# A change to a kernel

A Trainium2 kernel in raw Bass. Each change is traced through the code before it is run; then its result is given, and at the end why.

## The inputs

From the reference program:

~~~python
D_MODEL = 1024
BATCH = 1
SEQ = 256
DEPTH = 2
CONV_WIDTH = D_MODEL
CONV_K = 3
POOL_WIDTH = D_MODEL
POOL_GROUPS = 4
POOL_WINDOWS = (2, 4, 8, 16)
N_HEADS = 16
N_KV_HEADS = 4
HEAD_DIM = D_MODEL // N_HEADS
WINDOW = 128
BLOCK = 128
N_BUCKETS = 32
MAX_DISTANCE = 128
N_BRANCHES = 3
D_FF = -(-8 * D_MODEL // (3 * 256)) * 256
EPS = 1e-6
NEG_INF = -1e30
Q_WIDTH = N_HEADS * HEAD_DIM
KV_WIDTH = N_KV_HEADS * HEAD_DIM
IN_SIZES = (CONV_WIDTH, CONV_WIDTH, CONV_WIDTH, POOL_WIDTH, Q_WIDTH, KV_WIDTH, KV_WIDTH,
            D_MODEL, D_MODEL, D_MODEL)
IN_TOTAL = sum(IN_SIZES)
DEPTH_2 = 1
HG_HEADS = 4
HG_HD = 128
HG_WIDTH = HG_HEADS * HG_HD
HG_CHUNK = 64
NSA_HEADS = 8
NSA_KV_HEADS = 2
NSA_HD = 64
NSA_GROUP = NSA_HEADS // NSA_KV_HEADS
NSA_WIDTH = NSA_HEADS * NSA_HD
NSA_KV_WIDTH = NSA_KV_HEADS * NSA_HD
N_BRANCH = 3
CMP_BLOCK = 32
CMP_STRIDE = 16
CMP_HIDDEN = 256
SLC_BLOCK = 64
SLC_TOPK = 16
SLC_Q_CHUNK = 64
WIN = 512
WIN_Q_BLOCK = 128
ROPE_DIM = NSA_HD // 4
def setup_inputs(seed=0):
    out = dict(first_inputs(seed))
    for name, value in second_inputs(seed + 1).items():
        if name != "x":
            out[name + "_2"] = value
    return out
def setup_inputs(seed=0):
    import zlib
    import numpy as np
    out = dict(_drawn_inputs(seed))
    spreads = {}
    factors = {'pool_scale': 4.122,
     'attn_sink': 27.697,
     'g_ffn': 2.9,
     'g_final': 2.683,
     'norm1_g_2': 6.708,
     'hg_norm_g_2': 21.408,
     'q_norm_g_2': 91.269,
     'k_norm_g_2': 29.9,
     'pe_cmp_2': 200.0,
     'norm2_g_2': 19.899,
     'conv_b_2': 20.029}
    for name, (base, spread) in spreads.items():
        noise = np.random.default_rng([zlib.crc32(name.encode()), seed]).standard_normal(out[name].shape)
        drawn = base * np.exp(spread * noise) if base else spread * noise
        out[name] = __import__('jax').numpy.asarray(drawn.astype(out[name].dtype))
    for name, factor in factors.items():
        out[name] = (out[name] * factor).astype(out[name].dtype)
    return out
~~~

## The kernel

This version passes the check below. Parts that the changes do not touch are left out, as marked.

~~~python
from contextlib import ExitStack
import math
import numpy as np
import concourse.bass as bass
from concourse import mybir
F32 = mybir.dt.float32
F32R = mybir.dt.float32r
I32 = mybir.dt.int32
ALU = mybir.AluOpType
ACT = mybir.ActivationFunctionType
AX = mybir.AxisListType
P = 128
T = 256
NT = T // P
D = 1024
KT = D // P
L = 2
H1, KV1, HD = 16, 4, 64
PAIRS1 = H1 // 2
UNITS1 = PAIRS1 * NT
# ... lines 21 to 26 stand in the diff
EPS = 1e-6
NEG = -1e30
CHUNK = 2048
RING = 4
F_MIN = 2.0 ** -63
ROUND = 1.5 * 2.0 ** 23
TWO_PI = (6.28125, float(np.float32(1.934051513671875e-3)), 2 * math.pi - 6.28125 - 1.934051513671875e-3)
PI_LOW = 3.1415925
HG = 4
H2 = 8
NCMP = (T - 32) // 16 + 1
UNITS2 = 3 * (H2 // 2)
LEVELS = [1, 2, 4, 8, 16, 32, 64]
PADW = 16
PW = T + 2 * PADW
LAYER_JOBS = (
    [("v", 0), ("k", 0)] + [("q", j) for j in range(4)] + [("kd", 0), ("kd", 1)]
    + [(n, j) for j in range(4) for n in ("c", "x", "b")]
    + [(n, j) for j in range(4) for n in ("ga", "wa")]
# ... lines 46 to 52 left out
JOB = {job: k for k, job in enumerate(LAYER_JOBS)}
ACT_JOBS = [x for x in LAYER_JOBS if x[0] in ("k", "v", "c", "u", "ga", "gp", "gt")]
DVE_JOBS = [x for x in LAYER_JOBS if x[0] in ("q", "kd", "x", "b", "wa", "wp", "wt", "gate", "up")]
ATT_STEPS = UNITS1 + 3
ATT_EARLY = [JOB["c", 0] + i for i in (2, 3, 5, 6, 8, 9, 11)] + [JOB["ga", 0] + i for i in range(7)]
ATT_LAYER = ([{k: i for i, k in enumerate(ATT_EARLY + [JOB["gp", j] for j in range(4)] + [JOB["wp", 3]])}]
             + [{k: i for i, k in enumerate([JOB["c", 0]] + ATT_EARLY + [JOB["gp", j] for j in range(4)])}] * (L - 1))
# ... lines 60 to 62 left out
ADA_AT = {k: a for a, k in enumerate([JOB["gt", j] for j in range(4)] + list(range(JOB["gate", 1], NJOBS)))}
assert len(ADA_AT) == ADA_L
GATES = [("ga", j) for j in range(4)] + [("gp", j) for j in range(4)] + [("gt", j) for j in range(4)] \
    + [("gate", j) for j in range(FJ)]
def ffn_order(first, second):
    out = []
    for j in range(FJ):
        out += [(first, j), (second, j)]
        if 0 < j < FJ - HELD:
            out.append(("down", j - 1))
    return out + [("down", j) for j in range(FJ - 1 - HELD, FJ)]
def layer_stream(l):
    ffn = ffn_order("gate", "up")[1:]
    cut = ffn.index(("down", 4)) + 1
    ahead = (l + 1, "v", 0) if l + 1 < L else (L, "nq", 0)
    second = [] if l + 1 < L else [(L, "nq", 1)]
    later = ffn.index(("down", 5)) + 1
    return [(l, *c) for c in (
        [("v", 0)] * (l == 0) + [("k", 0)] + [("q", j) for j in range(4)]
        + [(n, j) for j in range(4) for n in ("c", "x", "b")]
        + [(n, j) for j in range(4) for n in ("ga", "wa")]
# ... lines 84 to 88 left out
STREAM = [x for l in range(L) for x in layer_stream(l)] + [(L, *c) for c in (
# ... lines 90 to 93 left out
    + ffn_order("fa", "fv"))]
# ... lines 95 to 98 left out
AHEAD = [(l, "gate", 0) for l in range(L)] + [(l, "v", 0) for l in range(1, L)] + [(L, "nq", 0), (L, "nq", 1), (L, "out", 3), (L, "fa", 0)]
# ... lines 100 to 104 left out
BLOCK2_JOBS = (
# ... lines 106 to 108 left out
    + [(n, j) for j in range(FJ) for n in ("fa", "fv")]
# ... lines 110 to 112 left out
HG_STEPS = 2 + len(LEVELS)
NQ, NK = H2, 6
# ... lines 115 to 129 left out
def kernel_body(nc, x_in, stream, ada, params, consts, masks, positions, rel_bias,
                      onehot, inv_count, sink, bias_rows, rows_in, c_in, norm_rows, out):
    with ExitStack() as ctx:
        def sb(name, shape, dt=F32):
            return ctx.enter_context(nc.sbuf_tensor(name, shape, dt))
        def sem(name):
            return ctx.enter_context(nc.semaphore(name))
# ... lines 137 to 156 left out
        sinks = sb("sinks", [P, L * H1])
        invc = sb("invc", [P, 4 * 16])
        rel_bias_sb = sb("rel_bias_sb", [33, H1])
# ... lines 160 to 170 left out
        q_first = nc.alloc_sbuf_tensor_at("q_first", [P, H1 // 2, T], F32R, offset=arena_at + 4 * Q_FIRST)
        q_last = nc.alloc_sbuf_tensor_at("q_last", [P, H1 // 2, T], F32R, offset=arena_at + 4 * Q_LAST)
# ... lines 173 to 191 left out
        bias_t = one(H1, 3 * P)
        ao_first = one(PAIRS1 // 2, T)
        ao_last = one(H1 // 2, T)
# ... lines 195 to 211 left out
        def q_heads(j, odd):
            a = 4 * j % (H1 // 2) + odd
            return (q_first if j < 2 else q_last), slice(HD * odd, HD * (odd + 1)), \
                slice(HD * (1 - odd), HD * (2 - odd)), slice(a, a + 3, 2)
# ... lines 216 to 266 left out
        fy = arena[:, 8 * HG * T:8 * HG * T + 6 * T].rearrange("p (a b c) -> p a b c", a=3, b=2)
# ... lines 268 to 274 left out
        beside = {"gate": feed.rearrange("p a k t -> p a (k t)"),
                  "v": v_beside[:, :, :], "nq": nq_beside[:, :, :],
                  "out": nq_beside[:, :, :], "fa": fa_beside[:, :, :]}
# ... lines 278 to 285 left out
        bias_dram = nc.dram_tensor("bias_by_distance", (H1 * SHIFTS * (SKEW + 1),), F32, kind="Internal").ap()
# ... lines 287 to 293 left out
        def stat(u, row, groups):
            return st[:, u % 2, 4 * row:4 * row + groups]
# ... lines 296 to 301 left out
            at, w = PARAMS[name]
            return prm[:, at + a:at + (w if n is None else a + n)]
        def cc(name, a=0, n=None):
            at, w = CONSTS[name]
            return cst[:, at + a:at + (w if n is None else a + n)]
        ident = cc("ident")
        def layer_params(l):
            return prmc("layer", 48 * l, 8), prmc("layer", 48 * l + 8, 8), prmc("layer", 48 * l + 16, 8), \
                prmc("layer", 48 * l + 24, 24)
        w_loaded = [sem(f"w_loaded{i}") for i in range(RING)]
        small_loaded = sem("small_loaded")
        tables_in = sem("tables_in")
        bias_loaded = sem("bias_loaded")
        x_loaded = [sem("x_loaded0"), sem("x_loaded1")]
        block2_loaded = sem("block2_loaded")
        first_loaded = sem("first_loaded")
        first_tables = sem("first_tables")
        ada_loaded = [sem("ada_loaded0"), sem("ada_loaded1")]
        bias_psum = sem("bias_psum")
        bias_sb = sem("bias_sb")
        bias_out = sem("bias_out")
        bias_in = sem("bias_in")
        c_loaded = sem("c_loaded")
        c_sig = sem("c_sig")
        row_loaded = sem("row_loaded")
        mod_ready = sem("mod_ready")
        mod_out = sem("mod_out")
        x_ready = sem("x_ready")
        sq_ready = sem("sq_ready")
        var_ready = sem("var_ready")
        xs_ready = sem("xs_ready")
        x_turned = sem("x_turned")
        std_ready = sem("std_ready")
        h_ready = sem("h_ready")
        tile_done = sem("tile_done")
        tile_turned = sem("tile_turned")
        tile_high = sem("tile_high")
        tile_ready = sem("tile_ready")
        tok_ready = sem("tok_ready")
        tok_turned = sem("tok_turned")
        gain_in = sem("gain_in")
        xg_ready = sem("xg_ready")
        x_scaled = sem("x_scaled")
# ... lines 345 to 351 left out
        job_done = sem("job_done")
# ... lines 353 to 365 left out
        down_used = sem("down_used")
# ... lines 367 to 440 left out
        fa_read = sem("fa_read")
# ... lines 442 to 444 left out
        fsig = sem("fsig")
# ... lines 446 to 455 left out
        def release2(job):
            n, j = job
            if n in ("fa", "fv"):
                return fa_read, 2 * j + (n == "fv") + 1
            return act_evac, L * len(ACT_JOBS) + EVACUATED.index(job) + 1
        def chunk_read(x):
            l, n, j = x
            if n == "down":
                return down_used, l * FJ + j + 1
            k = (JOB["wp", 3] if n == "wp" else JOB[n, j]) if l < L else BJ[n, j]
            return job_done, l * NJOBS + k + 1
        def loaded(x):
            return w_loaded[AT[x] % RING], (AT[x] // RING + 1) * 16
        row_bank = [[JOB["wt", 2 * n + i] % 4 for i in range(NT)] for n in range(2)]
        def x_quarter(q):
            return x[:, q[0], q[1] * 2 * T:(q[1] + 1) * 2 * T]
        def reader_of_gate(i, l):
            n, j = GATES[i]
            if n == "ga":
# ... lines 475 to 480 left out
        FFN_BANK = {"gate": 2, "up": 0, "fa": 0, "fv": 2}
# ... lines 482 to 507 left out
                for s in range(RING):
                    src = stream[it * RING + s]
                    sp.wait_ge(wl_ready, it * (2 * RING) + 2 * (s + 1 - RING))
                    sp.dma_start(ring[:, s, :], src).then_inc(w_loaded[s], 16)
            for g in range(looped, NCHUNKS):
                sp.wait_ge(wl_ready, 2 * (g - RING + 1))
                if STREAM[g - RING] in UNSPLIT:
                    sp.wait_ge(cmp_used, UNSPLIT.index(STREAM[g - RING]) // 2 + 1)
                sp.dma_start(ring[:, g % RING, :], stream[g]).then_inc(w_loaded[g % RING], 16)
            for i, q in enumerate(QUARTERS["rows"]):
                sp.wait_ge(out_ready, i + 1)
                sp.dma_start(out[q[0] * P:(q[0] + 1) * P, q[1] * 2 * T:(q[1] + 1) * 2 * T], x_quarter(q)) \
                    .then_inc(out_done, 16)
            sp.wait_ge(out_done, 64)
        @block.gpsimd
        def _(pool):
            pool.wait_ge(bias_sb, 1)
            by_distance = S1.rearrange("p u h s -> p (u h s)")[0:H1, 0:SKEW]
# ... lines 526 to 537 stand in the diff
                pool.dma_start(dst, src).then_inc(block2_loaded, 16)
            pool.wait_ge(c_sig, 2)
            pool.dma_start(gain[:, :], norm_rows[0].partition_broadcast(P)).then_inc(gain_in, 16)
            row_at = {10: 1, ADA_L + 2: 2, ADA_L + 10: 3}
            for a in range(NADA):
                if a in row_at:
                    i = row_at[a]
                    pool.wait_ge(xs_ready, 4 * i + 4)
                    pool.dma_start(gain[:, :], norm_rows[i].partition_broadcast(P)).then_inc(gain_in, 16)
                if a % ADA_L == 0:
                    pool.wait_ge(s_done, (a // ADA_L + 1) * UNITS1)
                if a >= 2:
                    pool.wait_ge(ada_summed, a - 1)
                pool.dma_start(ada_ring[:, a % 2, :], ada[a]).then_inc(ada_loaded[a % 2], 16)
            pool.wait_ge(x_ready, 8 * L + 4)
            for a in (SC, hid4, V4, kcmp):
                pool.memset(a, 0.0).then_inc(zeroed, 1)
            pool.wait_ge(job_done, L * NJOBS + BJ["nq", 1] + 1)
# ... lines 556 to 567 left out
        def _(pe):
# ... lines 569 to 591 left out
            def product(out_, a, b, first, last):
                pe.matmul(out_, a[0], b[0], start=first, stop=False)
                pe.matmul(out_, a[0], b[1], start=False, stop=False)
                return pe.matmul(out_, a[1], b[0], start=False, stop=last)
            def project(b, c, rhs, ready={}, at=0, kts=KT, parts=(0, 1)):
                w = [chunk(c, T, part) for part in range(2)]
                to, cols = ([a(m) for m in range(2)] for a in (lambda m: bank[b][:, m * T:(m + 1) * T],
                                                               lambda m: slice(m * P, (m + 1) * P)))
# ... lines 600 to 641 left out
            def tile_lows(b, c, at, last):
                w = chunk(c, T, 1)
                for m in range(2):
                    for k in range(KT):
                        if m == 0 and k % 4 == 0:
                            split_wait(c, k // 4)
                        mm = pe.matmul(bank[b + m][:, T + at.start:T + at.stop], w[:, k, m * P:(m + 1) * P], h[:, 0, k, at],
                                       start=False, stop=last and k == KT - 1)
                return mm
            def project_rows(c, lhs, half, banks, ready={}, parts=(0, 1), ks=range(4)):
                k0 = 4 * half
                w = [chunk(c, 2 * T, part) for part in range(2)]
                for i in parts:
                    at = slice(i * P, (i + 1) * P)
                    for k in ks:
# ... lines 657 to 663 left out
                for i in parts:
                    at = slice(i * P, (i + 1) * P)
                    for k in ks:
# ... lines 667 to 670 left out
                return mm
            def pairs_of(semaphore, base):
                return {2 * j: (semaphore, base + j + 1) for j in range(KT // 2)}
            def project_tokens(b, c, parts=(0, 1), kts=range(KT), ready={}):
                w = [chunk(c, T, part) for part in range(2)]
                for m in parts:
                    to, at = bank[b][:, m * T:(m + 1) * T], slice(m * P, (m + 1) * P)
                    for k in kts:
                        if m == 0 and k % 4 == 0:
                            high_wait(c, k // 4)
                        if (m, k) in ready:
                            pe.wait_ge(*ready[m, k])
                        for part in range(2):
                            pe.matmul(to, h[:, part, k, at], w[0][:, k, :], start=k + part == 0, stop=False)
                    for k in kts:
                        if m == 0 and k % 4 == 0:
                            split_wait(c, k // 4)
                        mm = pe.matmul(to, h[:, 0, k, at], w[1][:, k, :], start=False, stop=k == KT - 1)
# ... lines 689 to 695 stand in the diff
                        at = slice(i * P, (i + 1) * P)
                        for k in ks:
                            if i == 0 and 0 in halves_:
                                (split_wait if which else high_wait)(c, k)
                            place = 2 * (j % FEED) + k
                            for n in halves_:
                                cols = slice(n * 2 * T, (n + 1) * 2 * T)
                                for part in range(1 if which else 2):
# ... lines 704 to 711 stand in the diff
                project_tokens(bs[0], (l, *first), (0,), ready=rows_in_)
                project_tokens(bs[1], (l, *second), (0,), range(4))
                turn_tile(t + 1, 1, turned)
                project_tokens(bs[1], (l, *second), (0,), range(4, KT))
                project_tokens(bs[0], (l, *first), (1,), ready=rows_in_).then_inc(job_done, 1)
                project_tokens(bs[1], (l, *second), (1,)).then_inc(job_done, 1)
            def turn_pairs(b, source):
                for m in range(2):
                    for i in range(NT):
                        mm = pe.transpose(bank[b][:, m * T + i * P:m * T + (i + 1) * P], source(m, i), ident)
                return mm
            pe.wait_ge(bias_loaded, 48)
            pe.matmul(bank[4][0:H1, :], rel_bias_sb[:, :], onehot_sb, start=True, stop=True).then_inc(bias_psum, 1)
            for l in range(L):
                def scores(i):
                    p, n = divmod(i, NT)
                    if i == 0:
                        pe.wait_ge(dve_evac, l * len(DVE_JOBS) + dve_count(("kd", 1)))
                    if i >= 1:
                        pe.wait_ge(s_read, l * UNITS1 + i)
                    for hh in range(2):
                        head = 2 * p + hh
                        q_ = (q_first if head < H1 // 2 else q_last)[:, head % (H1 // 2), n * P:(n + 1) * P]
# ... lines 735 to 759 left out
                for k, (name, j) in enumerate(LAYER_JOBS):
# ... lines 761 to 796 left out
                    elif name == "wo":
                        project_rows(c, h, 1, row_bank[1], parts=(1,), ks=(0, 1))
                        turn_tile(2 * l + 1, 0, (4, 5))
                        mm = project_rows(c, h, 1, row_bank[1], parts=(1,), ks=(2, 3))
# ... lines 801 to 805 left out
                    elif (name, j) == ("gate", 1):
                        project_both(FFN_BANK[name], c, (0,))
                        pe.wait_ge(tok_ready, l + 1)
                        turn_pairs(JOB["up", 0] % 4, lambda m, i: tmp[:, i, m * P:(m + 1) * P]).then_inc(tok_turned, 1)
# ... lines 810 to 814 left out
                    mm.then_inc(job_done, 1)
                    if name == "up" and j < FJ - HELD:
                        pe.wait_ge(act_ready, l * FJ + j)
                        down((l, "down", j - 1), j - 1).then_inc(down_used, 1)
# ... lines 819 to 826 left out
                for j in range(FJ - 1 - HELD, FJ - 2):
                    pe.wait_ge(act_ready, l * FJ + j + 1)
                    down((l, "down", j), j).then_inc(down_used, 1)
                pe.wait_ge(act_ready, l * FJ + FJ - 1)
                down((l, "down", FJ - 2), FJ - 2, (0,))
                pe.wait_ge(act_ready, l * FJ + FJ)
                if l == L - 1:
                    for a in range(2):
                        down((l, "down", FJ - 1), FJ - 1, (0,), halves_=(a,)).then_inc(quarter_done, 1)
                    for a in range(2):
                        mm = down((l, "down", FJ - 2), FJ - 2, (1,), halves_=(a,))
                        if a == 1:
                            mm.then_inc(down_used, 1)
                            turn_tile(2 * L, 0, (4, 5))
                        mm = down((l, "down", FJ - 1), FJ - 1, (1,), halves_=(a,))
                        mm.then_inc(quarter_done if a == 0 else down_used, 1)
                    continue
                down((l, "down", FJ - 1), FJ - 1, (0,)).then_inc(tile_done, 1)
                down((l, "down", FJ - 2), FJ - 2, (1,)).then_inc(down_used, 1)
                down((l, "down", FJ - 1), FJ - 1, (1,), (0,))
                turn_tile(2 * l + 2, 0, (4, 5))
                down((l, "down", FJ - 1), FJ - 1, (1,), (1,)).then_inc(down_used, 1)
                if l + 1 < L:
                    two_token_jobs(((l + 1, ("v", 0)), (l + 1, ("k", 0))), (JOB["v", 0] % 4, JOB["k", 0] % 4), 2 * l + 1, (6, 7))
            def level(i):
# ... lines 852 to 855 left out
                last = i == HG_STEPS - 1
                for hd in range(HG):
                    for m in range(1 if last else 2):
                        q_, k_ = (hq, hk) if i == 0 else (hqh, hkh)
                        mm = pe.matmul(bank[6 + hd // 2][:, (hd % 2 * 2 + m) * P:(hd % 2 * 2 + m + 1) * P],
                                       k_[:, hd, m * P:(m + 1) * P],
                                       q_[:, hd, (1 if last else m) * P:(2 if last else m + 1) * P],
                                       start=True, stop=True)
                mm.then_inc(level_done, 1)
            def rows(name, j, lhs, half, banks, ready={}, parts=(0, 1)):
                mm = project_rows((L, name, j), lhs, half, banks, ready, parts)
                if 1 in parts:
                    mm.then_inc(job_done, 1)
            def columns_of(name, j, b, parts=(0, 1)):
                mm = project(b, (L, name, j), h, parts=parts)
                if 1 in parts:
                    mm.then_inc(job_done, 1)
            def tokens_of(name, j, b, parts):
                mm = project_tokens(b, (L, name, j), parts)
                if 1 in parts:
                    mm.then_inc(job_done, 1)
# ... lines 877 to 946 left out
            def scores2(q):
# ... lines 948 to 951 left out
                for a, p in enumerate(ps):
                    for br in range(2):
                        at = (2 * a + br) * K
                        for hh in range(2):
                            r = slice(hh * HD, (hh + 1) * HD)
# ... lines 957 to 986 left out
            def hg_output():
                pe.wait_ge(level_read, HG_STEPS)
                pe.wait_ge(*release2(("hi", 1)))
                for hd in range(HG):
                    at = slice(hd * P, (hd + 1) * P)
# ... lines 992 to 1005 left out
            project_rows((L, "nq", 1), h, 1, (0, 1), kt_rows(0), parts=(0,), ks=(0, 1))
            turn_tile(2 * L, 1, (6, 7))
            project_rows((L, "nq", 1), h, 1, (0, 1), parts=(0,), ks=(2, 3))
            pe.wait_ge(*kt_rows(1)[0])
            project_rows((L, "nq", 0), h, 0, (0, 1), parts=(1,)).then_inc(job_done, 1)
            pe.wait_ge(*kt_rows(1)[4])
            project_rows((L, "nq", 1), h, 1, (0, 1), parts=(1,)).then_inc(job_done, 1)
# ... lines 1013 to 1090 left out
            project_rows((L, "out", 2), feed, 1, (4, 5), parts=(1,)).then_inc(job_done, 1)
            project_rows((L, "out", 3), feed, 1, (6, 7), parts=(1,), ks=(0, 1))
            turn_tile(2 * L + 1, 0, (4, 6))
            project_rows((L, "out", 3), feed, 1, (6, 7), parts=(1,), ks=(2, 3)).then_inc(job_done, 1)
# ... lines 1095 to 1097 left out
            def first_lows(name, a, b, last=True):
                return tile_lows(FFN_BANK[name], (L, name, 0), slice(a, b), last)
            for half in range(2):
                first_highs("fa", 0, half)
                first_highs("fv", 0, half)
            turn_tile(2 * L + 1, 1, (5, 7))
            first_lows("fa", 0, P, False)
            first_highs("fa", 1, 0)
            first_highs("fv", 1, 0)
            first_highs("fa", 1, 1)
            first_lows("fa", P, T).then_inc(job_done, 1)
            first_highs("fv", 1, 1)
            first_lows("fv", 0, T).then_inc(job_done, 1)
            for k, (name, j) in enumerate(BLOCK2_JOBS):
                if name not in ("fa", "fv") or j == 0:
                    continue
                pe.wait_ge(pair_read, 2 * (j - 1) + (name == "fv") + 1)
                project_both(FFN_BANK[name], (L, name, j)).then_inc(job_done, 1)
                if name == "fv" and 1 <= j < FJ - HELD:
                    pe.wait_ge(act_ready, L * FJ + j)
                    down((L, "down", j - 1), j - 1).then_inc(down_used, 1)
            for j in range(FJ - 1 - HELD, FJ - 1):
# ... lines 1120 to 1128 stand in the diff
                act.dma_start(dst, src).then_inc(bias_loaded, 16)
            def split_high(x, halves_=(0, 1)):
                if 0 in halves_:
                    act.wait_ge(*loaded(x))
                    if x in BEFORE:
                        act.wait_ge(*chunk_read(BEFORE[x]))
                if x == (0, "v", 0):
                    act.wait_ge(*loaded(x))
                for half in halves_:
                    n = slice(half * CHUNK // 2, (half + 1) * CHUNK // 2)
                    act.copy(split_of(x)[:, 0, n], ring[:, AT[x] % RING, n]).then_inc(wh_ready, 1)
            def next_high(x, halves_=(0, 1)):
                if x in NEXT:
                    split_high(NEXT[x], halves_)
            def square(k, order, i):
                q = QUARTERS[order][i]
                if k == 0:
                    act.wait_ge(x_loaded[q[0]], 16)
# ... lines 1147 to 1154 left out
            def norm_stats(k, order):
# ... lines 1156 to 1158 left out
                if k == 0:
                    act.wait_ge(bias_psum, 1)
                    act.activation(S1.rearrange("p u h s -> p (u h s)")[0:H1, 0:512], bank[4][0:H1, :], ACT.Copy,
# ... lines 1162 to 1189 left out
            for l in range(L):
# ... lines 1191 to 1216 left out
                for k, (name, j) in enumerate(LAYER_JOBS):
                    if name == "gate" and 2 <= j <= FJ - HELD:
                        next_high((l, "down", j - 2))
                    src = halves(k % 4)
                    if (l, name, j) == (0, "ga", 0):
# ... lines 1222 to 1225 left out
                    if (name, j) in ACT_JOBS or name in ("q", "kd") or (name, j) == ("gate", 0):
                        act.wait_ge(job_done, l * NJOBS + k + 1)
                    elif name in ("gate", "up") and j >= 1:
                        act.wait_ge(job_done, l * NJOBS + k + 1)
# ... lines 1230 to 1241 left out
                    elif name == "q":
                        for odd in range(2):
                            q_, own, _, heads = q_heads(j, odd)
                            e = act.copy(q_[own, heads, :], src[own])
# ... lines 1246 to 1296 left out
                for j in range(FJ - 1 - HELD, FJ - 2):
                    next_high((l, "down", j))
                load_sqrt()
                if l + 1 < L:
# ... lines 1301 to 1303 left out
                    next_high((l, "down", FJ - 2))
# ... lines 1305 to 1308 left out
                    next_high((l, "down", FJ - 1))
# ... lines 1310 to 1325 left out
            next_high((L - 1, "down", FJ - 2), (0,))
# ... lines 1327 to 1331 left out
            next_high((L - 1, "down", FJ - 2), (1,))
            final_moved(1, 1)
            next_high((L - 1, "down", FJ - 1))
# ... lines 1335 to 1339 left out
            def job_wait(name, j):
                act.wait_ge(job_done, L * NJOBS + BJ[name, j] + 1)
# ... lines 1342 to 1350 left out
            def forget(j, b):
                job_wait("hf", j)
                pairs = slice(2 * j, 2 * j + 2)
                act.activation(hsig[:, pairs, :], halves(b), ACT.Sigmoid)
                act.activation(hk[:, pairs, :], halves(b), ACT.Sigmoid, scale=-1.0).then_inc(act_evac, 1)
            def queries(j, b):
                job_wait("hq", j)
                pairs = slice(2 * j, 2 * j + 2)
# ... lines 1359 to 1396 left out
            split_high((L, "hf", 1), halves_=(0,))
# ... lines 1398 to 1404 left out
            split_high((L, "hf", 1), halves_=(1,))
# ... lines 1406 to 1413 left out
            split_high((L, "hq", 1), halves_=(0,))
            forget(1, 5)
            split_high((L, "hq", 1), halves_=(1,))
            act.wait_ge(qk_turned, 2)
            for i in range(NT):
                src, at = bank[2 + i].rearrange("p (a t) -> p a t", a=4), slice(i * P, (i + 1) * P)
# ... lines 1420 to 1425 left out
            split_high((L, "vv", 0), halves_=(0,))
            query_exp(1)
            split_high((L, "vv", 0), halves_=(1,))
# ... lines 1429 to 1438 left out
            split_high((L, "hi", 0), halves_=(0,))
            act.wait_ge(ng_done, 1)
            act.activation(ng_turn, bank[4][0:24, 0:T], ACT.Tanh, scale=0.5).then_inc(ng_sig, 1)
            split_high((L, "hi", 0), halves_=(1,))
# ... lines 1443 to 1446 left out
            split_high((L, "hi", 1), halves_=(0,))
# ... lines 1448 to 1450 left out
            split_high((L, "hi", 1), halves_=(1,))
# ... lines 1452 to 1459 left out
            for g in range(2):
                half, at = slice(g * HD, (g + 1) * HD), slice(g * NCMP, (g + 1) * NCMP)
                act.copy(kcmp[half, at], bank[2][half, at])
            for i in range(4):
                rows_ = slice(32 * i, 32 * i + 32)
# ... lines 1465 to 1476 left out
            split_high((L, "hg", 1), halves_=(0,))
            key_exp(6)
            exps2(2)
            split_high((L, "hg", 1), halves_=(1,))
# ... lines 1481 to 1483 left out
            split_high((L, "out", 0), halves_=(0,))
# ... lines 1485 to 1487 left out
            split_high((L, "out", 0), halves_=(1,))
# ... lines 1489 to 1519 left out
            split_high((L, "out", 3), halves_=(0,))
            copy_turned2(10)
            split_high((L, "out", 3), halves_=(1,))
            split_high((L, "out", 2), halves_=(0,))
            copy_turned2(11)
            split_high((L, "out", 2), halves_=(1,))
            copy_mix(1)
            split_high((L, "fa", 0))
            split_high((L, "fv", 0))
# ... lines 1529 to 1531 left out
            deviation(5, 0)
            tile_moved(2 * L, 0, 0, (4, 6), gmod[:, 1, :], mod[:, 24:32])
            tile_moved(2 * L, 0, 1, (4, 6), gmod[:, 1, :], mod[:, 24:32])
            square(5, "rows", 2)
            square(5, "rows", 3)
            deviation(5, 1)
            next_high((L, "out", 2), (0,))
            tile_moved(2 * L, 1, 0, (5, 7), gmod[:, 1, :], mod[:, 24:32])
            tile_moved(2 * L, 1, 1, (5, 7), gmod[:, 1, :], mod[:, 24:32])
            next_high((L, "out", 2), (1,))
            for k, (name, j) in enumerate(BLOCK2_JOBS):
                if name not in ("fa", "fv"):
                    continue
                if name == "fa" and 2 <= j <= FJ - HELD:
                    next_high((L, "down", j - 2))
                act.wait_ge(job_done, L * NJOBS + k + 1)
                half = int(name == "fv")
                if j >= 1:
# ... lines 1550 to 1555 stand in the diff
                for m in range(2):
                    f = half * (FF // P) + 2 * j + m
# ... lines 1558 to 1566 stand in the diff
        def _(dve):
            steps = [0]
            def link(ins):
                steps[0] += 1
                ins.then_inc(dve_step, 1)
                dve.wait_ge(dve_step, steps[0])
            def stt(out_, a, s, b, op0=ALU.mult, op1=ALU.add):
                return dve.scalar_tensor_tensor(out_, a, s, b, op0, op1)
            def halves(b):
                return bank[b].rearrange("p (a b) -> p a b", a=2)
            def low(out_, value, high):
                return dve.tensor_tensor(out_, value, high.bitcast(F32), ALU.subtract)
            def split_low(x, half_=None):
                for half in range(2) if half_ is None else (half_,):
                    n = slice(half * CHUNK // 2, (half + 1) * CHUNK // 2)
                    dve.wait_ge(wh_ready, AT[x] * 2 + half + 1)
                    low(split_of(x)[:, 1, n], ring[:, AT[x] % RING, n], split_of(x)[:, 0, n]).then_inc(wl_ready, 1)
            def next_low(x, half_=None):
# ... lines 1585 to 1603 left out
            def scaled(k):
                for i in range(NT):
                    inverse(k, i)
                    for a in range(2):
                        part = slice(a * 2 * T, (a + 1) * 2 * T)
                        dve.tensor_scalar(xs[:, i, part], x[:, i, part], inv_dev[:, i:i + 1], None, ALU.mult).then_inc(xs_ready, 1)
            def scaled_tile(k, i):
                inverse(k, i)
                dve.wait_ge(gain_in, 16 * k)
                for a in range(2):
                    part = slice(a * 2 * T, (a + 1) * 2 * T)
                    stt(xs[:, i, part], x[:, i, part], inv_dev[:, i:i + 1], gain[:, part], op1=ALU.mult).then_inc(xs_ready, 1)
            def tile_low(t, i, a, banks):
                at = slice(i * P, (i + 1) * P)
# ... lines 1618 to 1624 left out
            def low_part(n, b0, g, shift=None, kts=range(KT)):
                for kt in kts:
# ... lines 1627 to 1630 left out
                    else:
                        split_value(h, slice(kt, kt + 1), moved[:, kt % 2:kt % 2 + 1, :]).then_inc(h_ready, 1)
            def normalise(k, n, b0, order, g, shift=None):
                rms(k, order)
                scaled(k)
                low_part(n, b0, g, shift)
            for l in range(L):
                g_mix, g_ffn, p_scale, conv_w = layer_params(l)
                sink_sb = sinks[:, l * H1:(l + 1) * H1]
                if l == 0:
                    rms(0, "rows")
                    scaled(0)
                    split_low((0, "v", 0), 0)
                    dve.wait_ge(first_tables, 32)
                    low_part(0, 0, g_mix, kts=range(0, 4))
                    split_low((0, "v", 0), 1)
                    low_part(0, 0, g_mix, kts=range(4, KT))
                    split_low((0, "k", 0))
                def softmax_in(i):
                    p, n = divmod(i, NT)
                    u = i % 2
                    dve.wait_ge(s_done, l * UNITS1 + i + 1)
# ... lines 1653 to 1660 stand in the diff
                            S1[:, u, hh, :], bank[4 + hh][:, 0:T], bias_t[:, 2 * p + hh, k0:k0 + T], HD ** -0.5,
                            sink_sb[:, 2 * p + hh:2 * p + hh + 1], ALU.add, ALU.max, mx[:, u, hh:hh + 1])
                    ins.then_inc(s_read, 1)
                    dve.wait_ge(s_read, l * UNITS1 + i + 1)
                    dve.tensor_tensor(sm[:, u, :], sink_sb[:, 2 * p:2 * p + 2], mx[:, u, :], ALU.subtract)
                    dve.tensor_scalar(nm[:, u, :], mx[:, u, :], -1.0, None, ALU.mult).then_inc(negmax, 1)
                def softmax_out(i):
                    u = i % 2
                    dve.wait_ge(exp_done, l * UNITS1 + i + 1)
                    link(dve.tensor_tensor(rd[:, u, :], rs[:, u, :], es[:, u, :], ALU.add))
                    link(dve.reciprocal(rd[:, u, :], rd[:, u, :]))
                    for hh in range(2):
                        ins = dve.tensor_scalar(S1[:, u, hh, :], S1[:, u, hh, :], rd[:, u, hh:hh + 1], None, ALU.mult)
                    ins.then_inc(p_ready, 1)
                for k, (name, j) in enumerate(LAYER_JOBS):
                    if 1 <= ATT_LAYER[l].get(k, ATT_STEPS) <= UNITS1:
                        softmax_out(ATT_LAYER[l][k] - 1)
                    if name == "gate" and 2 <= j <= FJ - HELD:
                        next_low((l, "down", j - 2))
                    src = halves(k % 4)
                    pair = slice(2 * j, 2 * j + 2)
                    if (l, name, j) == (0, "ga", 0):
# ... lines 1683 to 1687 left out
                    if name in ("x", "b", "wa", "wp", "wt") or (name, j) in (("wo", 1), ("up", 0)):
                        dve.wait_ge(job_done, l * NJOBS + k + 1)
                    if name == "q":
                        dve.wait_ge(q_high, l * 4 + j + 1)
                        for odd in range(2):
                            q_, own, other, heads = q_heads(j, odd)
                            ins = low(q_[other, heads, :], src[own], q_[own, heads, :])
# ... lines 1695 to 1720 left out
                    elif name == "u":
# ... lines 1722 to 1732 left out
                        for n, e in enumerate((slice(0, 8), slice(T - 8, T))):
# ... lines 1734 to 1738 left out
                        for n, e in enumerate((slice(0, 8), slice(T - 8, T))):
# ... lines 1740 to 1742 left out
                    elif name == "wa":
                        i = GATES.index(("ga", j))
                        dve.wait_ge(act_evac, l * len(ACT_JOBS) + act_count(("ga", j)))
                        gated(merged[:, pair, :], sig[:, i % 4], src).then_inc(dve_evac, 1)
                    elif name == "wp":
# ... lines 1748 to 1751 left out
                        for m in range(2):
                            row = merged[:, 2 * j + m, :]
                            ins = stt(row, tmp[:, m, :], p_scale[:, 2 * j + m:2 * j + m + 1], row)
                        link(ins)
                    elif name == "gt":
                        if j == 0:
                            dve.wait_ge(job_done, l * NJOBS + JOB["wp", 3] + 1)
# ... lines 1759 to 1770 left out
                    elif (name, j) == ("wo", 2):
# ... lines 1772 to 1778 left out
                        dve.wait_ge(job_done, l * NJOBS + JOB["wo", 3] + 1)
# ... lines 1780 to 1796 left out
                    elif name == "up":
                        dve.wait_ge(dve_evac, l * len(DVE_JOBS) + dve_count(("gate", j)))
                        if j == 0:
                            stt(tmp, tmp, 0.5, src, op1=ALU.mult).then_inc(tok_ready, 1)
                            dve.wait_ge(tok_turned, l + 1)
                            split_value(feed, slice(0, 2), src).then_inc(act_ready, 1)
                            dve.wait_ge(act_ready, l * FJ + 1)
                            dve.sem_inc(dve_evac, 1)
                        else:
# ... lines 1806 to 1813 left out
                            if j >= FEED:
                                dve.wait_ge(down_used, l * FJ + j - FEED + 1)
                            at = 2 * (j % FEED)
                            split_value(feed, slice(at, at + 2), tmp).then_inc(act_ready, 1)
# ... lines 1818 to 1838 left out
                for j in range(FJ - 1 - HELD, FJ - 2):
                    next_low((l, "down", j))
                dve.wait_ge(ada_summed, (l + 1) * ADA_L)
                link(dve.tensor_copy(mod[:, l * ADA_L:(l + 1) * ADA_L], mod_l[:, :]))
                if l + 1 < L:
# ... lines 1844 to 1849 left out
                    next_low((l, "down", FJ - 2), 0)
                    tile_low(t, 0, 0, (4, 5))
                    dve.wait_ge(down_used, l * FJ + FJ)
# ... lines 1853 to 1855 left out
                    next_low((l, "down", FJ - 2), 1)
                    variance(k, "rows", 1)
                    scaled_tile(k, 1)
                    next_low((l, "down", FJ - 1), 0)
                    tile_low(t, 1, 0, (6, 7))
                    tile_low(t, 1, 1, (6, 7))
                    next_low((l, "down", FJ - 1), 1)
# ... lines 1863 to 1867 left out
            def final_in(i, a):
                dve.wait_ge(*((quarter_done, 2 * i + a + 1) if (i, a) != (1, 1) else (down_used, L * FJ)))
# ... lines 1870 to 1874 left out
            def final_out(i):
                one_ = slice(i, i + 1)
# ... lines 1877 to 1889 left out
                for a in range(2):
                    part = slice(a * 2 * T, (a + 1) * 2 * T)
                    dve.tensor_scalar(xs[:, i, part], xs[:, i, part], inv2[:, one_], None, ALU.mult).then_inc(xs_ready, 1)
            def final_x(i):
                for a in range(2):
                    part = slice(a * 2 * T, (a + 1) * 2 * T)
# ... lines 1896 to 1904 left out
            def tile_split(n, i, a):
                if n == 1 or i == a:
                    dve.wait_ge(kt_moved, 2 * n + (i if n == 0 else 2 * i + a) + 1)
                kts, at = slice(4 * a, 4 * a + 4), slice(i * P, (i + 1) * P)
# ... lines 1909 to 1924 left out
            next_low((L - 1, "down", FJ - 2))
            next_low((L - 1, "down", FJ - 1))
            final_x(0)
            final_x(1)
            dve.wait_ge(job_done, L * NJOBS)
# ... lines 1930 to 1948 left out
            dve.wait_ge(job_done, L * NJOBS + BJ["nq", 1] + 1)
# ... lines 1950 to 2018 left out
            def rope(at, count):
                heads = slice(at, at + count)
                for i in range(NT):
                    for b in range(2):
                        ins = dve.tensor_tensor(crossed[:, i, heads, b, :], y[:, i, heads, 8 * (1 - b):8 * (2 - b)],
                                                rope_sin[:, i, heads, b, :], ALU.mult)
                link(ins)
                for i in range(NT):
                    ins = dve.tensor_tensor(y[:, i, heads, 0:ROPE].rearrange("p h (b d) -> p h b d", b=2),
                                            y[:, i, heads, 0:ROPE].rearrange("p h (b d) -> p h b d", b=2),
                                            rope_cos[:, i, heads, :, :], ALU.mult)
                link(ins)
                for i in range(NT):
                    for b, op in ((0, ALU.subtract), (1, ALU.add)):
                        part = y[:, i, heads, 8 * b:8 * b + 8]
                        ins = dve.tensor_tensor(part, part, crossed[:, i, heads, b, :], op)
                ins.then_inc(y_ready, 1)
            def gathered(kv):
                for par in range(2):
                    half = slice(par * HD, (par + 1) * HD)
                    row = (kcd if kv == 0 else vcd)[half].rearrange("p g (n a b) -> p a g n b", a=8, b=2)[:, :, :, :, par]
                    for far in range(2):
                        pe_ = prmc("pe", kv * 16 + far * 8, 8)[half, :].unsqueeze(2).broadcast_to([HD, 8, NCMP])
                        for g in range(2):
                            ins = dve.tensor_tensor(Z[half, kv, far * 8:far * 8 + 8, g * NCMP:(g + 1) * NCMP],
                                                    row[:, :, g, far:far + NCMP], pe_, ALU.add)
# ... lines 2045 to 2077 left out
            def softmax2_in(u):
# ... lines 2079 to 2084 left out
                for g in range(groups):
                    at = slice(g * width, (g + 1) * width)
# ... lines 2087 to 2107 left out
            def low_mix(p):
                dve.wait_ge(mix_high, p + 1)
                two_ = slice(HG + 2 * p, HG + 2 * p + 2)
# ... lines 2111 to 2275 left out
            split_low((L, "fa", 0))
# ... lines 2277 to 2281 left out
            def out_scaled(i):
                inverse(5, i)
                for a in range(2):
                    part = slice(a * 2 * T, (a + 1) * 2 * T)
                    dve.tensor_scalar(xs[:, i, part], x[:, i, part], inv_dev[:, i:i + 1], None, ALU.mult).then_inc(xs_ready, 1)
            def out_done_(j):
                return job_done, L * NJOBS + BJ["out", j] + 1
            split_low((L, "fv", 0), 0)
# ... lines 2290 to 2292 left out
            split_low((L, "fv", 0), 1)
# ... lines 2294 to 2306 left out
            for k, (name, j) in enumerate(BLOCK2_JOBS):
                if name not in ("fa", "fv"):
                    continue
                if name == "fa" and 2 <= j <= FJ - HELD:
                    next_low((L, "down", j - 2))
                if name in ("fa", "fv"):
                    half, b = int(name == "fv"), FFN_BANK[name]
# ... lines 2314 to 2317 left out
                if name in ("fa", "fv"):
                    half = int(name == "fv")
                    dve.wait_ge(fa_lin, 2 * j + half + 1)
                    for tap in (1, 0):
                        for m in range(2):
                            f = half * (FF // P) + 2 * j + m
                            d = 2 - tap
                            ins = stt(fy[:, half, m, d:T], conv_sum[:, half, m, 0:T - d],
                                      prmc("conv_w2", 44 * tap + f, 1), fy[:, half, m, d:T])
                        if tap:
                            link(ins)
                    ins.then_inc(fa_read, 1)
                if name == "fv":
                    dve.wait_ge(fa_read, 2 * j + 2)
                    dve.wait_ge(fsig, j + 1)
                    link(dve.tensor_tensor(fy[:, 0], fy[:, 0], fy[:, 2], ALU.mult))
                    link(dve.tensor_tensor(fy[:, 0], fy[:, 0], fy[:, 1], ALU.mult))
                    if j >= FEED:
                        dve.wait_ge(down_used, L * FJ + j - FEED + 1)
                    at = 2 * (j % FEED)
                    split_value(feed, slice(at, at + 2), fy[:, 0]).then_inc(act_ready, 1)
            for j in range(FJ - 1 - HELD, FJ):
                next_low((L, "down", j))
            dve.wait_ge(row_loaded, 32)
            for i, q in enumerate(QUARTERS["rows"]):
                half = gain[:, q[1] * 2 * T:(q[1] + 1) * 2 * T]
                dve.wait_ge(down_used, L * FJ + FJ + i)
# ... lines 2345 to 2354 left out
def shape_constants():
# ... lines 2356 to 2364 left out
    last = np.arange(NCMP) * 16 + 31
    ok = last[None, None] <= t[:, :, None]
# ... lines 2367 to 2386 left out
    return dict(consts=c, masks=masks, onehot=onehot, inv_count=(np.float32(1.0) / ends).reshape(-1),
                bias_rows=np.full((1, H1), NEG, np.float32))
# ... lines 2389 to 2394 left out
def lay_out_stream(a):
    out = np.empty((NCHUNKS, P, CHUNK), np.float32)
    for l in range(L):
        w = a["w_in"][l]
        parts = {"b": by_columns(w, 0, D), "c": by_columns(w, D, D), "x": by_columns(w, 2 * D, D),
                 "u": by_columns(w, 3 * D, D), "q": by_columns(w, 4 * D, D), "k": by_columns(w, 5 * D, T),
                 "v": by_columns(w, 5 * D + T, T), "ga": by_columns(w, 5 * D + 2 * T, D),
# ... lines 2402 to 2406 left out
                 "down": by_rows(a["w_down"][l])}
# ... lines 2408 to 2417 left out
    heads = w_out[HG * P:].reshape(2, 4, HD, D).transpose(1, 0, 2, 3).reshape(H2 * HD, D)
    quarters = by_quarters(np.concatenate([w_out[0:HG * P], heads], 0))
    parts = {"hq": by_columns(w, 0, 512), "hf": by_columns(w, 512, 512), "hi": by_halves((1024, 512)),
# ... lines 2421 to 2424 left out
             "out": [quarters[i] for i in (0, 2, 1, 3)], "fa": by_columns(a["w_up_2"][0], 0, FF),
             "fv": by_columns(a["w_up_2"][0], FF, FF), "down": by_rows(a["w_down_2"][0])}
# ... lines 2427 to 2459 left out
def lay_out_rows(a):
    heads = [a["q_norm_g_2"][0]] * NQ + [a["k_norm_g_2"][0, i] for i in (0, 0, 0, 0, 1, 1, 2, 2)]
    return np.concatenate([g[0:ROPE] for g in heads] + [a["hg_norm_g_2"][0]])
# ... lines 2463 to 2481 left out
~~~

## The check

Each version is built for the chip and then run in the instruction-level simulator with its race detector on. The run must end, and the outputs must be finite and agree with the reference within bounds. A version can fail by a data race, a semaphore race, a deadlock, NaN or inf, wrong values, a read of memory that it has not written, or a refusal by the build. The simulator fills memory that was never written with NaN and refuses most reads of bytes that still belong to an earlier tile.

## Change 1, to the kernel above

~~~diff
--- before.py
+++ after.py
@@ -21,6 +21,7 @@
 WINDOW = 128
 SKEW = 512
 SHIFTS = 16
+BIAS_HEADS = 4
 FF = 2816
 FJ = FF // T
 HELD = 2
@@ -526,12 +527,21 @@
             pool.dma_start(bias_dram.rearrange("(h q n) -> h q n", h=H1, q=SHIFTS)[:, :, 0:SKEW],
                            by_distance.unsqueeze(1).broadcast_to([H1, SHIFTS, SKEW])).then_inc(bias_out, 16)
             pool.wait_ge(bias_out, 16)
-            for q0 in range(0, P, SHIFTS):
-                pool.dma_start(bias_t[q0:q0 + SHIFTS], bass.AP(bias_dram.tensor, P - 1 - q0, [
-                    [SKEW, SHIFTS], [SHIFTS * (SKEW + 1), H1], [1, 3 * P]])).then_inc(bias_in, 16)
-            pool.wait_ge(bias_in, 16 * (P // SHIFTS))
+            def bias_group(g):
+                heads, row = slice(BIAS_HEADS * g, BIAS_HEADS * (g + 1)), SHIFTS * (SKEW + 1)
+                for q0 in range(0, P, SHIFTS):
+                    pool.dma_start(bias_t[q0:q0 + SHIFTS, heads], bass.AP(bias_dram.tensor, BIAS_HEADS * g * row + P - 1 - q0, [
+                        [SKEW, SHIFTS], [row, BIAS_HEADS], [1, 3 * P]])).then_inc(bias_in, 16)
+            bias_group(0)
+            pool.wait_ge(job_done, JOB["c", 0])
+            bias_group(1)
+            pool.wait_ge(job_done, JOB["x", 1])
+            bias_group(2)
             pool.wait_ge(job_done, JOB["x", 2])
             pool.dma_start(c_row, c_in.partition_broadcast(P)).then_inc(c_loaded, 16)
+            pool.wait_ge(job_done, JOB["b", 3])
+            bias_group(3)
+            pool.wait_ge(job_done, JOB["ga", 2])
             pool.dma_start(pos_sb[:, :], positions.rearrange("a (n p) -> p (a n)", p=P),
                            allow_slow_non_contiguous=True).then_inc(block2_loaded, 16)
             for dst, src in ((rows_sb[:, :], rows_in.partition_broadcast(P)), (pair_mask[:, :, :], masks)):
@@ -689,7 +699,7 @@
                 return mm
             def tile_rows(t):
                 return {(i, 4 * a): (tile_ready, 4 * t + 2 * i + a + 1) for i in range(NT) for a in range(2)}
-            def down(c, j, parts=(0, 1), ks=range(2), halves_=range(2)):
+            def down(c, j, parts=(0, 1), ks=range(2), halves_=range(2), weights=(0, 1)):
                 w = [chunk(c, D, part) for part in range(2)]
                 def each(which, last):
                     for i in parts:
@@ -704,8 +714,9 @@
                                     mm = pe.matmul(bank[4 + 2 * i + n], feed[:, part, place, at], w[which][:, k, cols],
                                                    start=j + k + part + which == 0, stop=last and j == FJ - 1 and k == 1)
                     return mm
-                each(0, False)
-                return each(1, True)
+                for which in weights:
+                    mm = each(which, which == 1)
+                return mm
             def two_token_jobs(names, bs, t, turned):
                 (l, first), (_, second) = names
                 rows_in_ = tile_rows(t)
@@ -1120,9 +1131,13 @@
                 pe.wait_ge(act_ready, L * FJ + j + 1)
                 down((L, "down", j), j).then_inc(down_used, 1)
             pe.wait_ge(act_ready, L * FJ + FJ)
-            for i in range(NT):
-                for a in range(2):
-                    down((L, "down", FJ - 1), FJ - 1, (i,), halves_=(a,)).then_inc(down_used, 1)
+            last = (L, "down", FJ - 1)
+            for a in range(2):
+                down(last, FJ - 1, (0,), halves_=(a,), weights=(0,))
+            for a in range(2):
+                down(last, FJ - 1, (0,), halves_=(a,), weights=(1,)).then_inc(down_used, 1)
+            for a in range(2):
+                down(last, FJ - 1, (1,), halves_=(a,)).then_inc(down_used, 1)
         @block.scalar
         def _(act):
             for dst, src in ((rel_bias_sb[0:32, :], rel_bias), (rel_bias_sb[32:33, :], bias_rows), (onehot_sb, onehot)):
@@ -1550,6 +1565,9 @@
                     act.wait_ge(fa_read, 2 * (j - 1) + half + 1)
                 act.copy(conv_sum[:, half], cross_part(FFN_BANK[name])).then_inc(conv_cross, 1)
                 next_high((L, name, j))
+                if name == "fv":
+                    act.wait_ge(fa_read, 2 * j + 1)
+                    act.activation(fy[:, 2], fy[:, 0], ACT.Sigmoid).then_inc(fsig, 1)
                 act.wait_ge(pair_read, 2 * j + half + 1)
                 if j >= 1:
                     act.wait_ge(act_ready, L * FJ + j)
@@ -1558,9 +1576,6 @@
                     e = act.activation(fy[:, half, m, :], conv_sum[:, half, m, :], ACT.Identity,
                                        bias=prmc("conv_b2", f, 1), scale=prmc("conv_w2", 88 + f, 1))
                 e.then_inc(fa_lin, 1)
-                if name == "fa":
-                    act.wait_ge(fa_read, 2 * j + 1)
-                    act.activation(fy[:, 2], fy[:, 0], ACT.Sigmoid).then_inc(fsig, 1)
             for j in range(FJ - 1 - HELD, FJ):
                 next_high((L, "down", j))
         @block.vector
@@ -1653,8 +1668,9 @@
                     if i >= 2:
                         dve.wait_ge(pt_done, l * UNITS1 + i - 1)
                     if i == 0:
-                        dve.wait_ge(bias_in, 16 * (P // SHIFTS))
                         dve.wait_ge(small_loaded, 32)
+                    if l == 0:
+                        dve.wait_ge(bias_in, 16 * (P // SHIFTS) * (2 * p // BIAS_HEADS + 1))
                     k0 = P * (1 - n)
                     for hh in range(2):
                         ins = dve.tensor_tensor_reduce(
~~~

### Trace

1. The diff in order.
- Constants: `BIAS_HEADS = 4`.
- GpSimd queue: the 8 loads of `bias_t` become 4 groups of 8, each load 16 partitions by 4 heads, all on `bias_in`. The pool wait for 128 on `bias_in` goes. New gates sit on `job_done`, and the `pos_sb` load is now also behind `JOB["ga", 2]`.
- `down`: gains `weights`. The loop runs `each(which, which == 1)`.
- PE tail: row tile 0 (banks 4, 5) runs high weights for both halves, then low weights with `down_used`. Row tile 1 (banks 6, 7) is as before.
- ScalarE: the `fy[:, 2]` sigmoid with `fsig` moves from the end of the "fa" pass into the "fv" pass, ahead of the linear tap.
- VectorE: `softmax_in` in layer 0 waits for `bias_in` at 128 * (2 * p // 4 + 1), for every i.

2. Addresses of the split load. `row` = 16 * 513 = 8208. For g = 0, q0 = 0 the start is 127; for g = 3 it is 12 * 8208 + 127 - q0. The largest index is 98496 + 127 + 15 * 512 + 3 * 8208 + 383 = 131310, against 16 * 8208 = 131328 elements. The destination `bias_t[q0:q0 + 16, 4g:4g + 4]` has shape [16, 4, 384], matching the pattern [16, 4, 384]. The same row offset of 127 - q0 + 512 * q is kept, and q0 = 112 starts at 15. Addresses and shapes are right.

3. Values of `bias_in`. Units are i = 2p + n. i = 0..3 wait for 128, i = 4..7 for 256, i = 8..11 for 384, i = 12..15 for 512. Heads 2p + hh at i = 3 are 2 and 3, group 0; at i = 4 they are 4 and 5, group 1. The thresholds name the right group by count. Layer 1 reads after the same engine has passed 512, so the `l == 0` guard drops nothing.

4. Can the gates hang? Indices: v 0, k 1, q 2..5, kd 6..7, c0 8, x0 9, b0 10, c1 11, x1 12, x2 15, b3 19, ga0 20, ga2 24. In layer 0, `ATT_EARLY` places steps 0..6 at 10, 11, 13, 14, 16, 17, 19 and steps 7..13 at 20..26. Unit 4 needs group 1, gated on 8 jobs done, and comes at job 16. Unit 8 (step 8, job 21) needs group 2, gated on 12. Unit 12 (job 25) needs group 3, gated on 19. The pool waits between them (15, 24) are for later positions of the same queue, and 24 comes after group 3 is issued. `c_loaded` stays behind `JOB["x", 2]` as before. Every gate opens before its consumer, so no cycle shows here.

5. `S1` is the source of the DRAM write and later the softmax buffer. Group 0 is issued after `pool.wait_ge(bias_out, 16)`, and any count on `bias_in` comes after that, so VectorE's first overwrite of `S1` stays ordered.

6. Does the count identify the loads? Group 0 is 8 DMAs for 128. Next on the pool stands only `pool.wait_ge(job_done, JOB["c", 0])`, value 8, and then group 1 adds to the same `bias_in`. The question is whether `job_done` reaching 8 implies that group 0 has landed. It is raised by PE for v, k, q and kd. In the schedule attention step 0, the first reader of `bias_t`, stands at job 10, later than those eight. VectorE's first wait on `bias_in` is in `softmax_in(0)`. Nothing printed makes the first eight jobs depend on `bias_in`. So group 1 may be in flight while some DMA of group 0 is not complete.

7. Does the shared queue repair that? The DMA page of the Trainium skill says that completion is not ordered by the issuing queue, and that two DMAs in flight on one semaphore let a wait pass before the earlier one has fully landed; it asks for one semaphore per in-flight slot. SWDGE posts +1 from each of 16 engines. With 7 DMAs of group 0 complete (112) and 16 further counts, some of them from group 1 loads, `bias_in` is 128. `softmax_in(0)` then reads `bias_t` heads 0 and 1 on some partitions that may not be written. The removed `pool.wait_ge(bias_in, 128)`, placed behind group 0, would have separated groups 0 and 1; in the old code, besides, 128 was the total of every increment, so no other set could meet it.

8. Is it repeated? Group 2 is issued at 12 jobs done, while the wait for 256 is in unit 4 at job 16. The 12th job is c1 at index 11, so the gate is not behind that wait. Increments of group 2 can therefore fill the 256. Group 3 at 19 jobs lies before unit 8 at job 21, whose wait is 384. So the same pattern occurs three times.

9. Tail of `down`. j = 10 gives `start=j + k + part + which == 0` false everywhere, so the accumulation is only reordered. `stop` is set with `which` = 1, k = 1. In the calls with `weights=(0,)`, half 0 takes `high_wait(c, k)`; half 1 follows in PE order. In `weights=(1,)`, half 0 takes `split_wait`. `down_used` rises four times in the order banks 4, 5, 6, 7, agreeing with VectorE's `L * FJ + FJ + i`. When bank 4 is released, PE works on 5 to 7 only. Other callers use the default `(0, 1)` and get the old sequence. The name `last` is a parameter or local inside the nested functions printed.

10. The moved sigmoid. It reads `fy[:, 0]` after `fa_read` is 2j + 1, raised by VectorE's "fa" taps, which need only `fa_lin` 2j + 1 from the earlier ScalarE pass. VectorE multiplies after `fsig` j + 1, and its "fv" taps need `fa_lin` 2j + 2, which follows the sigmoid on ScalarE. No cycle for j = 0, 5 or 10. For the overwrite of `fy[:, 2]` from j - 1: the "fa" pass already waited `act_ready` at L * FJ + j, raised after the multiply that reads it. The products on `fy[:, 0]` come after `fsig`, so the sigmoid sees the unmultiplied value.

11. The `pos_sb`, `rows_sb` and `pair_mask` loads move later only. Their readers' lines and the arena overlaps of `bias_t` are partly left out, so they stay out of the verdict.

12. Weighing: addresses, thresholds, the `down` split and the sigmoid move hold. The standing fault is that `bias_in` counts four groups with no completion order between them. It is met first at VectorE's wait for 128 in unit 0 of layer 0. The gate on 8 jobs may in practice give group 0 time to land, but no wait proves it, and a detector that follows ordering should report a wait that different increments can meet. The data race on `bias_t` is its consequence and ranks second. The forecast is a semaphore race.

Verdict before the run: it fails with a semaphore race (chance of passing: 22 in 100).

### Result

The version failed with a semaphore race.

~~~text
SemaphoreRace: DVE (I-12452) waits for semaphore $117 bias_in >= 128, which can be met by Pool (I-220) (incremented it to 16), Pool (I-221) (incremented it to 32), Pool (I-222) (incremented it to 48), Pool (I-223) (incremented it to 64), Pool (I-224) (incremented it to 80), Pool (I-225) (incremented it to 96), Pool (I-226) (incremented it to 112), Pool (I-227) (incremented it to 128) and also by Pool (I-229) (incremented it to 144), Pool (I-230) (incremented it to 160), Pool (I-231) (incremented it to 176), Pool (I-232) (incremented it to 192), Pool (I-233) (incremented it to 208), Pool (I-234) (incremented it to 224), Pool (I-235) (incremented it to 240), Pool (I-236) (incremented it to 256): on hardware the wait may pass after either.
~~~

## Trying a fix

Steps 6 to 8 found it. The wait `bias_in >= 128` is group 0's, I-220 to I-227; I-229 to I-236 are group 1, issued behind `job_done` alone. Groups 2 and 3 repeat this for 256 and 384. Each group must await its predecessors' full count.

~~~diff
--- before.py
+++ after.py
@@ -530,4 +530,6 @@
             def bias_group(g):
                 heads, row = slice(BIAS_HEADS * g, BIAS_HEADS * (g + 1)), SHIFTS * (SKEW + 1)
+                if g:
+                    pool.wait_ge(bias_in, 16 * (P // SHIFTS) * g)
                 for q0 in range(0, P, SHIFTS):
                     pool.dma_start(bias_t[q0:q0 + SHIFTS, heads], bass.AP(bias_dram.tensor, BIAS_HEADS * g * row + P - 1 - q0, [
~~~

The GpSimd queue now waits for 128, 256 and 384 before groups 1, 2 and 3. Their increments therefore come after all those that VectorE's waits count, and only group 3 can complete 512. The new waits need only loads already issued, so they add no cycle. The split, the job gates, `down` and the sigmoid move stay. The remaining risk is a second fault in the later `pos_sb` load or in left-out lines. Chance of passing: 85 in 100.

The patched version passed the check.

The pass confirms that the added waits remove the race; the patched version was not run on a chip. The patch cures the fault and keeps the split. It gives up overlap between groups: each later group, and the loads behind it, wait for the earlier ones. "Each group must await its predecessors' full count" is too strong, since a semaphore per group, or issuing the next group only after VectorE's wait for the earlier one, would also serve. No other place to mend shows.

## Why change 1 failed

The deciding rule is in the Trainium skill's DMA page: completion is not ordered by the issuing queue, and DMAs in flight on one semaphore can fill each other's counts. Before the change, no further increment of `bias_in` existed, so its final total could stand for all the loads. A chip could be harmed too, since the reads of `bias_t` by `dve.tensor_tensor_reduce` could meet stale bytes; no chip run shows it.

The trace in hindsight. The forecast was right. Steps 6 and 7 decided it. Step 4 and step 8 place units 4, 8 and 12 at jobs 16, 21 and 25, but the lines that call `softmax_in` are left out, so those positions are likely rather than shown. The message names only the first group's wait; the two later ones were mended with it, and no run tested them alone. The patched version's pass settles, for the simulator, the doubts on addresses, gates, the `down` split, the moved sigmoid and the later `pos_sb` load, all of which it keeps.

To carry over. When a batch of DMAs is split into groups that consumers await at partial totals of one semaphore, check whether a later group can be issued before an earlier group's full count is proved. If it can, give each group its own semaphore, or order the next group's issue after the earlier group's full count or after the consumer's wait for it.
